# A change to a kernel

A Trainium2 kernel in raw Bass. Each change is traced through the code before it is run; then its result is given, and at the end why.

## The inputs

From the reference program:

~~~python
D_MODEL = 1024
BATCH = 1
SEQ = 256
DEPTH = 2
D_MIX = D_MODEL
GROUP_W = D_MIX // 4
HEAD_DIM = 64
GLA_HEADS = GROUP_W // HEAD_DIM
GLA_GATE_RANK = 16
GLA_GATE_NORMALIZER = 16.0
GLA_CHUNK = 64
FOX_HEADS = GROUP_W // HEAD_DIM
FOX_BLOCK = 128
SSM_HEADS = GROUP_W // HEAD_DIM
SSM_HEAD_DIM = HEAD_DIM
SSM_GROUPS = 2
SSM_STATE = 128
SSM_CONV = 4
SSM_CHUNK = 128
SSM_XBC = GROUP_W + 2 * SSM_GROUPS * SSM_STATE
SC_GROUPS = 4
SC_CONV = 3
D_FF = 2816
EPS = 1e-6
GLA_COLS = 4 * GROUP_W + GLA_GATE_RANK
FOX_COLS = 3 * GROUP_W + FOX_HEADS
SSM_COLS = GROUP_W + SSM_XBC + SSM_HEADS
SC_COLS = 3 * GROUP_W
IN_COLS = GLA_COLS + FOX_COLS + SSM_COLS + SC_COLS
NSA_HEADS = 8
NSA_KV_HEADS = 2
NSA_GROUP = NSA_HEADS // NSA_KV_HEADS
MOBA_HEADS = 8
MIX_WIDTH = (NSA_HEADS + MOBA_HEADS) * HEAD_DIM
ROT_DIM = HEAD_DIM // 4
ROPE_THETA = 500000.0
CMP_LEN = 32
CMP_STRIDE = 16
CMP_HIDDEN = 256
SLC_BLOCK = 64
SLC_TOPN = 16
WINDOW = 512
MOBA_BLOCK = 256
MOBA_TOPK = 3
def setup_inputs(seed=0):
    out = dict(first_inputs(seed))
    for name, value in second_inputs(seed + 1).items():
        if name != "x":
            out[name + "_2"] = value
    return out
def setup_inputs(seed=0):
    import zlib
    import numpy as np
    out = dict(_drawn_inputs(seed))
    spreads = {}
    factors = {'ffn1_norm': 3.231,
     'gla_b_gate': 3.86,
     'gla_norm': 8.0,
     'fox_b_forget': 2.673,
     'fox_q_norm': 6.02,
     'fox_k_norm': 7.46,
     'fox_out_norm': 4.628,
     'ssm_conv_b': 3.214,
     'ssm_norm': 4.972,
     'sc_out_norm': 5.037,
     'ffn2_norm': 5.89,
     'norm_ffn1_2': 8.0,
     'norm_mix_2': 8.0,
     'pos_ck_2': 8.0,
     'pos_cv_2': 18.985,
     'norm_ffn2_2': 8.0,
     'norm_final_2': 7.847}
    for name, (base, spread) in spreads.items():
        noise = np.random.default_rng([zlib.crc32(name.encode()), seed]).standard_normal(out[name].shape)
        drawn = base * np.exp(spread * noise) if base else spread * noise
        out[name] = jnp.asarray(drawn.astype(out[name].dtype))
    for name, factor in factors.items():
        out[name] = (out[name] * factor).astype(out[name].dtype)
    return out
~~~

## The kernel

This version passes the check below. Parts that the changes do not touch are left out, as marked.

~~~python
from contextlib import ExitStack
import numpy as np
import concourse.bass as bass
from concourse import mybir
F32 = mybir.dt.float32
F32R = mybir.dt.float32r
I32 = mybir.dt.int32
ALU = mybir.AluOpType
ACT = mybir.ActivationFunctionType
AX = mybir.AxisListType.X
P = 128
SEQ, D, FF, DEPTH = 256, 1024, 2816, 2
NT = SEQ // P
KD = D // P
GW, HD, H = 256, 64, 4
# ... lines 16 to 19 left out
RING = 6
AHEAD = 4
STEPS = FF // P
FFN_SLOTS = 3 * STEPS
# ... lines 24 to 33 left out
NCMP = 15
NCT = 16
# ... lines 36 to 47 left out
    for name, width in fields:
# ... lines 49 to 53 left out
PAR1, PAR1_W = columns([("convw", 24), ("convb", 6), ("scw", 6), ("skip", 4), ("rbias", 1), ("ralog", 1), ("gbg", 2),
                        ("fqg", HD), ("fkg", HD), ("gup", GW), ("ygain", D)])
PAR2, PAR2_W = columns([("posk", NCT), ("posv", NCT), ("ck2", 4 * HD), ("cv2", 2 * HD)])
class Turns:
    def __init__(self):
        self.of, self.count, self.fulls = {}, [0] * 8, [0] * 8
    def add(self, name, bank, by_slot=None, times=1):
        self.of[name] = (bank, self.count[bank], self.fulls[bank], by_slot)
# ... lines 62 to 81 stand in the diff
            t.add(("wo", T, half), 4 + 2 * T + half, by_slot=end if (T, half) == (NT - 1, 1) else None)
def attention_turns(t, units, s_banks, pt_banks, o_bank):
    for u in range(units + 2):
# ... lines 85 to 99 left out
    for name, bank in (("ssd_xs", 5), ("ssd_b", 6), ("rowsT", 7), ("gla_kend", 4), ("ssd_sc", 3), ("ssd_seg0", 0),
                       ("ssd_seg1", 1), ("ssd_seg2", 2), ("ssd_seg3", 7), ("gla_att0", 5), ("gla_att1", 6), ("gla_kv", 2), ("fox_q", 7), ("fox_k", 4),
                       ("ssd_st", 3), ("ssd_y", 0), ("ssd_yoff", 1), ("gla_o", 5), ("sc_t", 6)):
# ... lines 103 to 119 left out
    for name, bank in (("kc", 4), ("vc", 5), ("cmp_s", 6), ("cmp_pt", 7), ("cmp_o0", 4), ("cmp_o1", 5)):
# ... lines 121 to 127 left out
class Layer:
    def __init__(self, l, blk):
        self.l, self.blk = l, blk
        self.turns = TURNS2 if blk else TURNS1
        pos = positions(MIX2 if blk else MIX1)
# ... lines 133 to 138 stand in the diff
        b, k, _, _ = self.turns.of[name]
        return b, self.l * self.turns.count[b] + (self.blk * DEPTH * TURNS1.count[b] + k)
    def fulls(self, name):
        b, _, k, _ = self.turns.of[name]
        return self.l * self.turns.fulls[b] + (self.blk * DEPTH * TURNS1.fulls[b] + k)
    def raw_use(self, n):
        place = self.pos[n] % RING
        per = [sum(p % RING == place for p in positions(m)) for m in (MIX1, MIX2)]
        return place, self.l * per[self.blk] + (self.blk * DEPTH * per[0] + sum(p % RING == place for p in self.pos[:n]))
    def before(self, n):
        p = self.pos[n] - RING
# ... lines 150 to 156 stand in the diff
        def sem(name):
            return ctx.enter_context(nc.semaphore(name))
        raw = sb("raw", [P, RING, SLOT])
        whi = sb("whi", [P, RING, SLOT], F32R)
        wlo = sb("wlo", [P, RING, SLOT], F32R)
        x = sb("x", [P, NT, D])
# ... lines 163 to 173 stand in the diff
        mix = sb("mix", [P, MIX_W])
        bank = [ctx.enter_context(nc.psum_tensor(f"bank{b}", [P, 512], F32)) for b in range(8)]
        def c_(name):
# ... lines 177 to 181 left out
        ident = c_("ident")
# ... lines 183 to 213 left out
        s_x, s_con, s_par, s_gain, s_out = sem("x_loaded"), sem("con_loaded"), sem("par_loaded"), sem("gain_loaded"), sem("out_stored")
        s_raw = [sem(f"raw_loaded{i}") for i in range(RING)]
        hi_done = sem("hi_done")
        split_done = sem("split_done")
        slot_used = sem("slot_used")
        bank_full = [sem(f"bank_full{b}") for b in range(8)]
# ... lines 220 to 227 stand in the diff
        sm_max = sem("sm_max")
        events = {}
        def ev(name):
            if name not in events:
                events[name] = sem(name)
            return events[name]
        def wait_full(eng, L, name):
            b, _, _, by_slot = L.turns.of[name]
            if by_slot is None:
                eng.wait_ge(bank_full[b], L.fulls(name) + 1)
            else:
                eng.wait_ge(slot_used, L.slot0 + (by_slot + 1 + RING))
        def wait_drained(eng, L, name):
            b, k = L.bank(name)
            eng.wait_ge(bank_read[b], k + 2)
        def claim(pe, L, name):
# ... lines 244 to 249 stand in the diff
            ins.then_inc(bank_full[L.bank(name)[0]], 1)
        def drained(L, name, ins):
            ins.then_inc(bank_read[L.bank(name)[0]], 1)
        class Own:
            def __init__(self, eng, done, L):
                self.eng, self.done, self.L, self.n = eng, done, L, 0
            def step(self, ins):
                self.n += 1
                ins.then_inc(self.done, 1)
            def wait(self):
                self.eng.wait_ge(self.done, self.L.chain0 + self.n)
            def link(self, ins):
                self.step(ins)
                self.wait()
            def close(self):
                assert self.n <= CHAIN, self.n
                self.eng.sem_inc(self.done, CHAIN - self.n)
        def raw_of(m):
            if m in (Q0, Q1):
# ... lines 269 to 276 stand in the diff
            def snap(value):
                return value if isinstance(value, int) else sp.snap(value)
            def load(L, n, i=0):
                place, uses = L.raw_use(n)
                slot = snap(L.slot0 + n + RING * i)
# ... lines 282 to 316 stand in the diff
                layer(l, 1)
# ... lines 318 to 337 stand in the diff
                    mm = pe.matmul(out, lo, thi[:, k, :], start=False, stop=(k == KD - 1))
                mm.then_inc(slot_used, 1)
            def tm_pair(L, n, out):
                wait_slot(L, n + 1)
                for T in range(NT):
                    for k in range(KD):
# ... lines 344 to 350 left out
                        if T == NT - 1 and k % 4 == 3:
                            mm.then_inc(slot_used, 1)
            def acc_slot(L, n, ahi, alo, acc, first, last, i=0):
# ... lines 354 to 364 stand in the diff
                        pe.matmul(o, alo[:, T * P:(T + 1) * P], hi, start=False, stop=False)
                        mm = pe.matmul(o, ahi[:, T * P:(T + 1) * P], lo, start=False, stop=last)
# ... lines 367 to 385 stand in the diff
                accs = lambda T, half: ("acc", f, T, half)
# ... lines 387 to 399 stand in the diff
                    gate_up(5, 0, i + 1, i)
                    down(7, 1, i)
                    gate_up(8, 1, i + 1, i)
                    down(10, 2, i)
                down(FFN_SLOTS - 1, STEPS - 1, last=True)
            def project_out(L, first_slot):
                if L.blk:
# ... lines 407 to 418 stand in the diff
                    if u < units:
                        out = claim(pe, L, ("s", u))
# ... lines 421 to 439 left out
            def first_mixer(L):
                lrT = m1("lrT", SEQ)
                for m in range(IP1):
                    out = claim(pe, L, ("ip", m))
                    n = FFN_SLOTS + 2 * m
# ... lines 445 to 451 stand in the diff
                        wait_drained(pe, L, ("ip", ROWS))
                        pe.wait_ge(s_par, 16 * L.deep + 16)
# ... lines 454 to 589 left out
            def second_mixer(L):
# ... lines 591 to 594 left out
                for m in range(IP2 + 1):
# ... lines 596 to 599 left out
                    elif m == GATES:
                        wait_slot(L, n)
                        r = L.pos[n] % RING
                        for T in range(NT):
                            for k in range(KD):
# ... lines 605 to 607 left out
                                pe.matmul(o, ahi, hi, start=(k == 0), stop=False)
                                pe.matmul(o, alo, hi, start=False, stop=False)
# ... lines 610 to 616 stand in the diff
                for c in range(2):
                    out = claim(pe, L, ("hid", c))
                    pe.wait_ge(ev(f"blk_ready{c}"), L.one)
                    for s in range(CMP_SLOTS):
# ... lines 621 to 623 left out
                        for k in range(8):
                            step = (s % 2) * 8 + k
# ... lines 626 to 630 left out
                        mm.then_inc(slot_used, 1)
                pe.wait_ge(s_par, 16 * L.deep + 16)
# ... lines 633 to 684 left out
                attention(L, UNITS, scores, values, lambda s: m2("P", 768)[:, s * 384:(s + 1) * 384],
                          lambda s: m2("pt", 768)[:, s * 384:(s + 1) * 384])
# ... lines 687 to 692 stand in the diff
                    norm(L, 0)
                    ffn(L, 0)
# ... lines 695 to 699 left out
        def _(act):
            def split_hi(L, n, i=0):
                place, uses = L.raw_use(n)
# ... lines 703 to 747 stand in the diff
                S, pr = psum(L, ("s", u)), probs[:, s * 384:(s + 1) * 384]
                nc.scalar.activation(pr[:, 0:P], S[:, 0:P], ACT.Exp, scale=scale, bias=nm[:, 2 * s:2 * s + 1], accum_out=rows[:, u:u + 1])
                drained(L, ("s", u), nc.scalar.activation(pr[:, P:3 * P], S[:, P:3 * P], ACT.Exp, scale=scale,
                                                          bias=nm[:, 2 * s + 1:2 * s + 2], accum_out=rows[:, units + u:units + u + 1]))
            def first_mixer(L, own):
# ... lines 753 to 756 left out
                act.wait_ge(s_par, 16 * L.deep + 16)
                for m in range(IP1):
# ... lines 759 to 761 left out
                    if m <= XBC2:
                        drained(L, ("ip", m), nc.scalar.copy(xbcu[:, 2 * m:2 * m + 2, 3:3 + SEQ], out[:].rearrange("p (t n) -> p t n", t=2)))
                    elif m in (ZG, GG):
                        drained(L, ("ip", m), nc.scalar.activation(m1("siluz" if m == ZG else "silug", 512), out[:], ACT.Silu))
                    elif m in keep:
                        if m == GV:
                            nc.scalar.copy(m1("avs", 256)[0:HD, :], out[HD:2 * HD, 0:GW])
                        drained(L, ("ip", m), nc.scalar.copy(keep[m], out[:]))
                    for n in (2 * m + 4, 2 * m + 5):
                        split_hi(L, FFN_SLOTS + n)
                    if 1 <= m <= 3:
                        act.wait_ge(ev(f"conv{m - 1}"), L.one)
                        for t in (2 * m - 2, 2 * m - 1):
                            ins = nc.scalar.activation(xbcs[:, t, :], xbcs[:, t, :], ACT.Silu, bias=p1("convb")[:, t:t + 1])
                        ins.then_inc(ev(f"xbc_act{m - 1}"), 1)
# ... lines 777 to 792 left out
                    if m == FK:
# ... lines 794 to 797 left out
                        nc.scalar.activation(gd, gd, ACT.Exp, scale=1.0 / 16).then_inc(ev("gla_exp"), 1)
                def take(name, dst, src, func=None):
                    wait_full(act, L, name)
                    drained(L, name, nc.scalar.activation(dst, src, func) if func else nc.scalar.copy(dst, src))
# ... lines 802 to 806 left out
                drained(L, "gla_kend", nc.scalar.copy(kendT[0:HD, 2, :], kend[0:HD, GW:2 * GW]))
# ... lines 808 to 813 left out
                for name, c in (("gla_o", 0), ("sc_t", 3 * GW)):
                    take(name, xs[:, :, c:c + GW], psum(L, name)[:].rearrange("p (t n) -> p t n", t=NT))
                for u in range(H):
# ... lines 817 to 823 stand in the diff
                nc.scalar.preload_act_table_set("exp_and_others")
                kx = m2("kx", 1024).rearrange("p (c g n) -> p c g n", c=2, g=2)
                keep = {VSW: m2("vsw", 512), MV0: m2("mv", 1024)[:, 0:512], MV1: m2("mv", 1024)[:, 512:1024]}
                for m in range(IP2 + 1):
                    out = psum(L, ("ip", m))
                    wait_full(act, L, ("ip", m))
                    if m == KVC:
                        src = out[:].rearrange("p (c n) -> p c n", c=2)
                        for g in range(2):
                            nc.scalar.copy(kx[0:HD, :, g, :], src[HD * g:HD * g + HD, :, :])
                            ins = nc.scalar.copy(kx[HD:P, :, g, 0:SEQ - 1], src[HD * g:HD * g + HD, :, 1:SEQ])
                        drained(L, ("ip", m), ins)
                    elif m in ROPED:
                        if m in (MQ1, MK0, MK1):
                            wait_drained(act, L, ("rot", {MQ1: KSW, MK0: MQ0, MK1: MQ1}[m]))
                        drained(L, ("ip", m), nc.scalar.copy(raw_of(m), out[:]))
                    elif m == GATES:
                        drained(L, ("ip", m), nc.scalar.activation(m2("gex", 64), out[:, 0:64], ACT.Exp, scale=-1.0))
                    else:
                        drained(L, ("ip", m), nc.scalar.copy(keep[m], out[:]))
                    for n in (2 * m + 4, 2 * m + 5) if m != GATES else (2 * m + 4,):
                        split_hi(L, FFN_SLOTS + n)
                for c in range(2):
                    act.wait_ge(ev(f"blk{c}"), L.one)
                    nc.scalar.copy(hhi[:, c * 480:(c + 1) * 480], m2("blk", 960)[:, c * 480:(c + 1) * 480]).then_inc(ev(f"blk_hi{c}"), 1)
# ... lines 849 to 851 left out
                for c in range(2):
                    act.wait_ge(ev(f"gelu_in{c}"), L.one)
                    nc.scalar.activation(m2("he", 64), m2("hu", 64), ACT.Exp, scale=-2.0 * (2.0 / np.pi) ** 0.5).then_inc(ev(f"gelu_e{c}"), 1)
# ... lines 855 to 857 left out
                nc.scalar.activation(m2("cs", 256), m2("cs", 256), ACT.Exp, scale=SCALE).then_inc(ev("cmp_exp"), 1)
                wait_full(act, L, "cmp_pt")
                drained(L, "cmp_pt", nc.scalar.copy(m2("cpT", 256), psum(L, "cmp_pt")[:, 0:256]))
# ... lines 861 to 863 left out
            act.wait_ge(s_x, 16)
            for n in range(AHEAD):
                split_hi(Layer(0, 0), n)
            for blk, mixer in enumerate((first_mixer, second_mixer)):
                with act.Fori(0, DEPTH) as l:
# ... lines 869 to 872 left out
                    norm(L, 1)
                    mixer(L, own)
# ... lines 875 to 941 stand in the diff
                wait_full(dve, L, ("s", u))
                S = psum(L, ("s", u))
                own.step(dve.tensor_reduce(mx[:, 2 * s:2 * s + 1], S[:, 0:P], AX, ALU.max))
                own.link(dve.tensor_reduce(mx[:, 2 * s + 1:2 * s + 2], S[:, P:3 * P], AX, ALU.max))
                dve.tensor_scalar(nm[:, 2 * s:2 * s + 2], mx[:, 2 * s:2 * s + 2], -scale, None, ALU.mult).then_inc(sm_max, 1)
            def keep_turned(L, u, pt):
                wait_full(dve, L, ("pt", u))
# ... lines 949 to 955 stand in the diff
            def bc(ap, shape):
                return ap.to_broadcast(shape)
            def convolve(own, dst, src, weights, taps):
                for k in range(taps):
                    for t, d in enumerate(dst):
                        s, w = src[t][:, k:k + SEQ], weights[:, t * taps + k:t * taps + k + 1]
                        if k == 0:
                            ins = dve.tensor_scalar(d, s, w, None, ALU.mult)
                        else:
                            ins = dve.scalar_tensor_tensor(d, s, w, d, ALU.mult, ALU.add)
# ... lines 966 to 970 left out
            def first_mixer(L, own):
# ... lines 972 to 980 left out
                dve.wait_ge(s_par, 16 * L.deep + 16)
                for m in range(IP1):
                    if m == ROWS:
                        wait_full(dve, L, ("ip", ROWS))
                        dve.tensor_copy(m1("lrT", SEQ)[0:16, :], rows_bank[0:16, 0:SEQ])
                        drained(L, ("ip", ROWS), dve.tensor_scalar(ru, rows_bank[:, SEQ:2 * SEQ], p1("rbias"), sel[:, 0:1], ALU.add, ALU.mult))
                    if m == DV:
# ... lines 988 to 990 left out
                        drained(L, ("ip", DV), dve.tensor_tensor(dcu[:, :, 2:2 + SEQ], m1("dc", 512).rearrange("p (t n) -> p t n", t=2),
# ... lines 992 to 1002 left out
                    if m == GQ:
# ... lines 1004 to 1017 left out
                        for i, name in enumerate(("FR", "DL", "DR")):
                            ins = dve.tensor_scalar(m1(name, SEQ), rcs, sel[:, 1 + 2 * i:2 + 2 * i], sel[:, 2 + 2 * i:3 + 2 * i], ALU.mult, ALU.add)
# ... lines 1020 to 1041 left out
                    if m == FV:
# ... lines 1043 to 1047 left out
                        rstd = inverse_root(own, stat[:, 160:176], 16, HD)
# ... lines 1049 to 1150 left out
            def second_mixer(L, own):
# ... lines 1152 to 1191 left out
                    dve.tensor_tensor(hlo[:, c * 480:(c + 1) * 480], m2("blk", 960)[:, c * 480:(c + 1) * 480],
                                      hhi[:, c * 480:(c + 1) * 480].bitcast(F32), ALU.subtract).then_inc(ev(f"blk_ready{c}"), 1)
# ... lines 1194 to 1198 left out
                for c in range(2):
# ... lines 1200 to 1213 left out
                    else:
                        for t in range(2):
# ... lines 1216 to 1218 left out
                            ins = dve.tensor_tensor(dst, a, b, ALU.mult)
# ... lines 1220 to 1234 left out
                drained(L, "cmp_s", dve.tensor_tensor(cs.rearrange("p (g n) -> p g n", n=16), s3, bc(cmx.unsqueeze(2), [P, 16, 16]), ALU.subtract))
# ... lines 1236 to 1246 left out
                for T in range(NT):
                    wait_full(dve, L, f"cmp_o{T}")
                    drained(L, f"cmp_o{T}", dve.tensor_tensor(
# ... lines 1250 to 1254 left out
                for u in range(UNITS + 3):
# ... lines 1256 to 1259 left out
                    if u >= 3 and (u - 3) % 4 == 3:
# ... lines 1261 to 1268 left out
                        for T in range(NT):
                            dst = t4[:, T] if kind < 2 else y4[:, T, 8 + h0:12 + h0, :]
                            ins = dve.tensor_tensor(dst, o4[:, T], bc(fac[:, T, :].unsqueeze(2), [P, 4, HD]), ALU.mult)
                        drained(L, ("o", q), ins)
                        if kind < 2:
                            wait_drained(dve, L, ("o", q))
                            yp = xs[:, :, h0 * HD:(h0 + 4) * HD]
                            own.step(dve.tensor_tensor(yp, yp, otmp.rearrange("p (t n) -> p t n", t=NT), ALU.add))
# ... lines 1277 to 1283 stand in the diff
            dve.wait_ge(s_x, 16)
            for n in range(AHEAD):
                split_lo(Layer(0, 0), n)
            for blk, mixer in enumerate((first_mixer, second_mixer)):
                with dve.Fori(0, DEPTH) as l:
# ... lines 1289 to 1292 left out
                    norm(L, own, 1)
                    mixer(L, own)
                    norm(L, own, 2)
# ... lines 1296 to 1302 stand in the diff
        con[:, CON[name][0]:CON[name][1]] = value
    p, c = np.arange(P)[:, None], np.arange(P)[None, :]
# ... lines 1305 to 1315 left out
        for row, factor, shift in picks:
# ... lines 1317 to 1322 left out
    n, T = np.arange(16)[None, None, None, :], np.arange(NT)[None, :, None, None]
# ... lines 1324 to 1327 left out
    cos, sin, turn = np.ones((P, SEQ), np.float32), np.zeros((P, SEQ), np.float32), np.zeros((P, P), np.float32)
# ... lines 1329 to 1376 left out
def second_mixer_slots(w_in, w_ck1, w_cv1, w_out):
# ... lines 1378 to 1388 left out
    for w in (w_ck1, w_cv1):
        for s in range(CMP_SLOTS):
            t, half = s // 2, s % 2
# ... lines 1392 to 1406 left out
def replicated(row):
    return np.broadcast_to(row, (P,) + row.shape)
def first_parameters(a, l):
    par = np.zeros((P, PAR1_W), np.float32)
# ... lines 1411 to 1429 left out
def second_parameters(a, l):
    par = np.zeros((P, PAR2_W), np.float32)
    for name, source in (("posk", "pos_ck_2"), ("posv", "pos_cv_2")):
# ... lines 1433 to 1436 left out
    return par
def kernel(**inputs):
    import concourse.bacc as bacc
# ... lines 1440 to 1450 stand in the diff
    }
    nc = bacc.Bacc("TRN2", target_bir_lowering=False, num_devices=1)
    args = [nc.dram_tensor(f"in_{name}_dram", array.shape, F32, kind="ExternalInput").ap() for name, array in arrays.items()]
    out_d = nc.dram_tensor("out_0_dram", (P, NT, D), F32, kind="ExternalOutput").ap()
# ... lines 1455 to 1457 left out
~~~

## The check

Each version is built for the chip and then run in the instruction-level simulator with its race detector on. The run must end, and the outputs must be finite and agree with the reference within bounds. A version can fail by a data race, a semaphore race, a deadlock, NaN or inf, wrong values, a read of memory that it has not written, or a refusal by the build. The simulator fills memory that was never written with NaN and refuses most reads of bytes that still belong to an earlier tile.

## Change 1, to the kernel above

~~~diff
--- before.py
+++ after.py
@@ -62,20 +62,19 @@
         self.count[bank] += times
         self.fulls[bank] += by_slot is None
 def norm_turns(t, w):
-    for T in range(NT):
-        for j in range(2):
-            t.add(("norm", w, T, j), 2 * T + j)
+    for j in range(KD // 2):
+        t.add(("norm", w, j), j)
 def ffn_turns(t, f, mixer):
     for s in range(2):
         t.add(("gu", f, s), s, by_slot=-1, times=STEPS // 2)
+    t.add(("R", f), 2)
     end = FFN_SLOTS - 1 + f * (FFN_SLOTS + mixer)
     for T in range(NT):
         for half in range(2):
             t.add(("acc", f, T, half), 4 + 2 * T + half, by_slot=end if (T, half) == (NT - 1, 1) else None)
 def out_turns(t, mixer):
-    for T in range(NT):
-        for j in range(2):
-            t.add(("yT", T, j), 2 * T + j)
+    for j in range(KD // 2):
+        t.add(("yT", j), j)
     end = FFN_SLOTS + mixer - 1
     for T in range(NT):
         for half in range(2):
@@ -133,6 +132,7 @@
         self.pos = pos + [pos[-1] + 1 + n for n in range(AHEAD)]
         self.one = l + 1
         self.deep = l + blk * DEPTH
+        self.each = self.deep + 1
         self.slot0 = l * (LAYER2 if blk else LAYER1) + blk * DEPTH * LAYER1
         self.chain0 = self.deep * CHAIN
     def bank(self, name):
@@ -150,7 +150,7 @@
         while p >= 0 and p not in self.pos:
             p -= RING
         return self.pos.index(p) if p >= 0 else p
-def build(nc, x_d, w_d, gain_d, par1_d, par2_d, con_d, out_d):
+def build(nc, x_d, w_d, gain_d, last_gain_d, par1_d, par2_d, con_d, out_d):
     with ExitStack() as ctx:
         def sb(name, shape, dt=F32):
             return ctx.enter_context(nc.sbuf_tensor(name, shape, dt))
@@ -163,11 +163,13 @@
         xs = sb("xs", [P, NT, D])
         thi = sb("thi", [P, KD, SEQ], F32R)
         tlo = sb("tlo", [P, KD, SEQ], F32R)
-        gain = sb("gain", [P, D])
+        gain = sb("gain", [P, 3 * KD])
+        ones = sb("ones", [P, P])
+        diag = sb("diag", [P, SEQ])
+        root = sb("root", [P, SEQ])
         par = sb("par", [P, max(PAR1_W, PAR2_W)])
         con = sb("con", [P, CON_W])
-        sg = sb("sg", [P, 2, SEQ])
-        hf = sb("hf", [P, 2, SEQ])
+        gu = sb("gu", [P, 2, 2, SEQ])
         hhi = sb("hhi", [P, 2 * NCT * 2 * NCMP], F32R)
         hlo = sb("hlo", [P, 2 * NCT * 2 * NCMP], F32R)
         stat = sb("stat", [P, 256])
@@ -220,8 +222,10 @@
         bank_read = [sem(f"bank_read{b}") for b in range(8)]
         sq_done = sem("sq_done")
         xs_ready = sem("xs_ready")
+        ones_set = sem("ones_set")
         thi_done = sem("thi_done")
         sg_done = sem("sg_done")
+        hf_done = sem("hf_done")
         hhi_done = sem("hhi_done")
         h_ready = sem("h_ready")
         act_own, dve_own = sem("act_own"), sem("dve_own")
@@ -244,6 +248,14 @@
             b, k = L.bank(name)
             pe.wait_ge(bank_read[b], k + 1)
             return bank[b]
+        def updated(eng, L, w, T, half):
+            if w == 0:
+                b, k = L.bank(("acc", 0, T, half))
+                eng.wait_ge(bank_read[b], k + 1)
+            else:
+                wait_drained(eng, L, ("acc", 0, T, half) if w == 1 else ("wo", T, half))
+        def gain_of(L, w, k):
+            return gain[:, w * KD + k:w * KD + k + 1]
         def psum(L, name):
             return bank[L.bank(name)[0]]
         def full(L, name, ins):
@@ -269,8 +281,6 @@
                 return m2("qraw", 1024)[:, (m - Q0) * 512:(m - Q0 + 1) * 512]
             s = [KSW, MQ0, MQ1, MK0, MK1].index(m) % 2
             return m2("rtmp", 1024)[:, s * 512:(s + 1) * 512]
-        def quarter(j, T):
-            return slice(4 * j, 4 * j + 4), slice(T * P, (T + 1) * P)
         block = ctx.enter_context(nc.Block())
         @block.sync
         def _(sp):
@@ -282,35 +292,33 @@
                 free = snap(L.slot0 + (L.before(n) + 1 + RING) + RING * i)
                 sp.wait_ge(split_done, free)
                 sp.dma_start(raw[:, place, :], w_d[bass.ds(slot, 1)].rearrange("a p n -> (a p) n")).then_inc(s_raw[place], 16)
-            def load_gain(L, w):
-                row = snap(L.deep * 3 + w)
-                used = snap((L.deep * 3 + w) * NT + NT)
-                sp.wait_ge(xs_ready, used)
-                sp.dma_start(gain[:], gain_d[bass.ds(row, 1)].rearrange("a p n -> (a p) n")).then_inc(s_gain, 16)
             def layer(l, blk):
                 L = Layer(l, blk)
                 mixer = MIX2 if blk else MIX1
-                load_gain(L, 0)
                 row = snap(l + 0)
-                done = snap(L.deep * 3 * NT + NT)
-                sp.wait_ge(xs_ready, done)
+                done = snap(L.slot0 + RING)
+                sp.wait_ge(slot_used, done)
                 src, width = (par2_d, PAR2_W) if blk else (par1_d, PAR1_W)
                 sp.dma_start(par[:, 0:width], src[bass.ds(row, 1)].rearrange("a p n -> (a p) n")).then_inc(s_par, 16)
                 with sp.Fori(0, FFN_SLOTS // RING) as i:
                     for n in range(RING):
                         load(L, n, i)
-                load_gain(L, 1)
                 for n in range(FFN_SLOTS, FFN_SLOTS + mixer):
                     load(L, n)
-                load_gain(L, 2)
                 with sp.Fori(0, FFN_SLOTS // RING) as i:
                     for n in range(RING):
                         load(L, FFN_SLOTS + mixer + n, i)
+                row = snap(L.deep + 1)
+                b, k = L.bank(("norm", 2, KD // 2 - 1))
+                used = snap(k + 2)
+                sp.wait_ge(bank_read[b], used)
+                sp.dma_start(gain[:], gain_d[bass.ds(row, 1)].rearrange("a p n -> (a p) n")).then_inc(s_gain, 16)
             def last_uses(last, place):
                 return (sum(p % RING == place for p in positions(MIX1)) + sum(p % RING == place for p in positions(MIX2))) * DEPTH \
                     + sum(p % RING == place for p in last.pos[:TAIL])
             sp.dma_start(x[:], x_d).then_inc(s_x, 16)
             sp.dma_start(con[:], con_d).then_inc(s_con, 16)
+            sp.dma_start(gain[:], gain_d[0]).then_inc(s_gain, 16)
             with sp.Fori(0, DEPTH) as l:
                 layer(l, 0)
             with sp.Fori(0, DEPTH) as l:
@@ -318,20 +326,24 @@
             last = Layer(DEPTH, 1)
             for n in range(TAIL):
                 load(last, n)
-            load_gain(last, 0)
-            sp.wait_ge(xs_ready, 2 * DEPTH * 3 * NT + NT + NT)
+            sp.wait_ge(slot_used, last.slot0 + RING)
+            sp.dma_start(par[:, 0:D], last_gain_d).then_inc(s_par, 16)
+            sp.wait_ge(xs_ready, NT)
             sp.dma_start(out_d, xs[:]).then_inc(s_out, 16)
             sp.wait_ge(s_out, 16)
+            sp.wait_ge(s_gain, 16 * (2 * DEPTH + 1))
             for place in range(RING):
                 sp.wait_ge(s_raw[place], 16 * last_uses(last, place))
         @block.tensor
         def _(pe):
             def wait_slot(L, n, i=0):
                 pe.wait_ge(split_done, L.slot0 + (n + 1 + RING) + RING * i)
-            def fm_tile(L, n, out, i=0):
+            def fm_tile(L, n, out, i=0, fresh=None):
                 wait_slot(L, n, i)
                 r = L.pos[n] % RING
                 for k in range(KD):
+                    if fresh is not None and k % 2 == 0:
+                        wait_drained(pe, L, ("norm", fresh, k // 2))
                     hi, lo = whi[:, r, k * P:(k + 1) * P], wlo[:, r, k * P:(k + 1) * P]
                     pe.matmul(out, hi, thi[:, k, :], start=(k == 0), stop=False)
                     pe.matmul(out, hi, tlo[:, k, :], start=False, stop=False)
@@ -354,11 +366,11 @@
                 wait_slot(L, n, i)
                 r = L.pos[n] % RING
                 if first:
+                    for half in range(2):
+                        for T in range(NT):
+                            claim(pe, L, acc(T, half))
+                for half in range(2):
                     for T in range(NT):
-                        for half in range(2):
-                            claim(pe, L, acc(T, half))
-                for T in range(NT):
-                    for half in range(2):
                         o = psum(L, acc(T, half))[:]
                         hi, lo = whi[:, r, half * 512:(half + 1) * 512], wlo[:, r, half * 512:(half + 1) * 512]
                         pe.matmul(o, ahi[:, T * P:(T + 1) * P], hi, start=first, stop=False)
@@ -367,19 +379,22 @@
                         if last and (T, half) != (NT - 1, 1):
                             full(L, acc(T, half), mm)
                 mm.then_inc(slot_used, 1)
-            def turn_tiles(L, names, source):
-                for j, name in enumerate(names):
-                    out = claim(pe, L, name)
-                    for c in range(4):
-                        mm = pe.transpose(out[:, c * P:(c + 1) * P], source[:, (4 * j + c) * P:(4 * j + c + 1) * P], ident)
-                    full(L, name, mm)
+            def turn_pair(L, name, j, source):
+                out = claim(pe, L, name)
+                for c in range(2):
+                    for T in range(NT):
+                        k = 2 * j + c
+                        mm = pe.transpose(out[:, c * SEQ + T * P:c * SEQ + (T + 1) * P], source[:, T, k * P:(k + 1) * P], ident)
+                full(L, name, mm)
             def norm(L, w):
-                for T in range(NT):
-                    pe.wait_ge(xs_ready, L.deep * (3 * NT) + (w * NT + T + 1 + NT))
-                    turn_tiles(L, [("norm", w, T, j) for j in range(2)], xs[:, T, :])
-                for T in range(NT):
-                    for j in range(2):
-                        wait_drained(pe, L, ("norm", w, T, j))
+                if w == 1:
+                    for T in range(NT):
+                        pe.wait_ge(ev(f"scaled{T}"), L.each)
+                for j in range(KD // 2):
+                    if w != 1 and j % 2 == 0:
+                        for T in range(NT):
+                            updated(pe, L, w, T, j // 2)
+                    turn_pair(L, ("norm", w, j), j, x if w != 1 else xs)
             def ffn(L, f):
                 base = f * (FFN_SLOTS + (MIX2 if L.blk else MIX1))
                 steps0 = (2 * L.deep + f) * STEPS
@@ -387,13 +402,16 @@
                 def gate_up(n, s, turn, i=0):
                     b, k = L.bank(("gu", f, s))
                     pe.wait_ge(bank_read[b], k + turn + 1)
-                    fm_tile(L, base + n, bank[b][:, 0:SEQ], i)
+                    fm_tile(L, base + n, bank[b][:, 0:SEQ], i, fresh=2 * f if n == 0 else None)
                     fm_tile(L, base + n + 1, bank[b][:, SEQ:2 * SEQ], i)
                 def down(n, step, i=0, first=False, last=False):
                     pe.wait_ge(h_ready, steps0 + step + 1 + 2 * i)
                     c = (step % 2) * SEQ
                     acc_slot(L, base + n, hhi[:, c:c + SEQ], hlo[:, c:c + SEQ], accs, first, last, i)
                 gate_up(0, 0, 0)
+                out = claim(pe, L, ("R", f))
+                pe.wait_ge(ev("diag_ready"), 2 * L.deep + f + 1)
+                full(L, ("R", f), pe.matmul(out[:, 0:SEQ], ones[:], diag[:], start=True, stop=True))
                 gate_up(2, 1, 0)
                 down(4, 0, first=True)
                 with pe.Fori(0, STEPS // 2 - 1) as i:
@@ -407,12 +425,11 @@
                     wait_drained(pe, L, ("o", UNITS // 4 - 1))
                 else:
                     pe.wait_ge(ev("y_ready"), L.one)
-                for T in range(NT):
-                    turn_tiles(L, [("yT", T, j) for j in range(2)], xs[:, T, :])
-                for T in range(NT):
-                    for j in range(2):
-                        wait_drained(pe, L, ("yT", T, j))
+                for j in range(KD // 2):
+                    turn_pair(L, ("yT", j), j, xs)
                 for k in range(KD):
+                    if k % 2 == 0:
+                        wait_drained(pe, L, ("yT", k // 2))
                     acc_slot(L, first_slot + k, thi[:, k, :], tlo[:, k, :], lambda T, half: ("wo", T, half), k == 0, k == KD - 1)
             def attention(L, units, scores, values, probs, turned):
                 for u in range(units + 2):
@@ -445,7 +462,7 @@
                     if m in (ZG, GG, FQ, FK, GV, FV):
                         tm_pair(L, n, out)
                     else:
-                        fm_tile(L, n, out[:, 0:SEQ])
+                        fm_tile(L, n, out[:, 0:SEQ], fresh=1 if m == 0 else None)
                         fm_tile(L, n + 1, out[:, SEQ:2 * SEQ])
                     if m == GK:
                         out = claim(pe, L, "gla_z")
@@ -610,7 +627,7 @@
                                 mm = pe.matmul(o, ahi, lo, start=False, stop=(k == KD - 1))
                         mm.then_inc(slot_used, 1)
                     else:
-                        fm_tile(L, n, out[:, 0:SEQ])
+                        fm_tile(L, n, out[:, 0:SEQ], fresh=1 if m == 0 else None)
                         fm_tile(L, n + 1, out[:, SEQ:2 * SEQ])
                     if m - 1 in ROPED:
                         rotate(m - 1)
@@ -687,6 +704,8 @@
                 project_out(L, FFN_SLOTS + 2 * IP2 + 1 + 2 * CMP_SLOTS)
             pe.sem_inc(slot_used, RING)
             pe.wait_ge(s_con, 16)
+            pe.wait_ge(s_x, 16)
+            pe.wait_ge(ones_set, 1)
             for blk, mixer in enumerate((first_mixer, second_mixer)):
                 with pe.Fori(0, DEPTH) as l:
                     L = Layer(l, blk)
@@ -703,45 +722,53 @@
                 act.wait_ge(s_raw[place], 16 * uses + 16 * i + 16)
                 act.wait_ge(slot_used, L.slot0 + (L.before(n) + 1 + RING) + RING * i)
                 nc.scalar.copy(whi[:, place, :], raw[:, place, :]).then_inc(hi_done, 1)
-            def quarters(L, q, name):
+            def squares(L, w, half):
                 for T in range(NT):
-                    for j in range(2):
-                        wait_full(act, L, name(T, j))
-                        k, t = quarter(j, T)
-                        nc.scalar.copy(thi[:, k, t], psum(L, name(T, j))[:].rearrange("p (k n) -> p k n", k=4)).then_inc(thi_done, 1)
-            def squares(L, w):
-                for T in range(NT):
-                    for half in range(2):
-                        if w == 0:
-                            b, k = L.bank(("acc", 0, T, half))
-                            act.wait_ge(bank_read[b], k + 1)
-                        else:
-                            wait_drained(act, L, ("acc", 0, T, half) if w == 1 else ("wo", T, half))
-                    nc.scalar.activation(xs[:, T, :], x[:, T, :], ACT.Square, accum_out=stat[:, P + T:P + T + 1]).then_inc(sq_done, 1)
+                    updated(act, L, w, T, half)
+                    h = slice(half * 512, half * 512 + 512)
+                    c = P + NT * half + T
+                    nc.scalar.activation(xs[:, T, h], x[:, T, h], ACT.Square, accum_out=stat[:, c:c + 1]).then_inc(sq_done, 1)
             def norm(L, w):
-                squares(L, w)
-                quarters(L, (0, 1, 3)[w], lambda T, j: ("norm", w, T, j))
+                act.wait_ge(s_gain, 16 * L.deep + 16)
+                squares(L, w, 0)
+                if w == 1:
+                    squares(L, w, 1)
+                    for n in range(FFN_SLOTS + 1, FFN_SLOTS + AHEAD):
+                        split_hi(L, n)
+                    act.wait_ge(ev("root_ready"), L.each)
+                    nc.scalar.activation(xs[:, 1, :], x[:, 1, :], ACT.Copy, scale=stat[:, 33:34]).then_inc(ev("scaled1"), 1)
+                for j in range(KD // 2):
+                    wait_full(act, L, ("norm", w, j))
+                    for c in range(2):
+                        k = 2 * j + c
+                        nc.scalar.activation(thi[:, k, :], psum(L, ("norm", w, j))[:, c * SEQ:(c + 1) * SEQ], ACT.Copy,
+                                             scale=gain_of(L, w, k)).then_inc(thi_done, 1)
+                if w != 1:
+                    squares(L, w, 1)
             def ffn(L, f):
                 base = f * (FFN_SLOTS + (MIX2 if L.blk else MIX1))
+                steps0 = (2 * L.deep + f) * STEPS
                 nc.scalar.preload_act_table_set("silu_and_others")
-                def step(s, turn, n, up, i=0, last=False):
+                def step(s, j, turn, n, i=0, last=False):
                     c = s * SEQ
                     b, k = L.bank(("gu", f, s))
-                    act.wait_ge(slot_used, L.slot0 + (base + up + 1 + RING) + RING * i)
-                    nc.scalar.activation(sg[:, s, :], bank[b][:, 0:SEQ], ACT.Silu).then_inc(sg_done, 1)
+                    act.wait_ge(bank_read[b], k + turn + 2)
+                    nc.scalar.activation(gu[:, s, 0, :], gu[:, s, 0, :], ACT.Silu).then_inc(sg_done, 1)
                     if not last:
                         split_hi(L, base + n, i)
-                    act.wait_ge(bank_read[b], k + turn + 2)
-                    nc.scalar.copy(hhi[:, c:c + SEQ], hf[:, s, :]).then_inc(hhi_done, 1)
-                    for m in range(0 if last else 1, 3):
+                    act.wait_ge(hf_done, steps0 + (j + 1) + 2 * i)
+                    nc.scalar.copy(hhi[:, c:c + SEQ], gu[:, s, 1, :]).then_inc(hhi_done, 1)
+                    for m in (1, 2) if not last else ():
                         split_hi(L, base + n + m, i)
-                step(0, 0, 4, 1)
-                step(1, 0, 7, 3)
+                wait_full(act, L, ("R", f))
+                drained(L, ("R", f), nc.scalar.copy(root[:], psum(L, ("R", f))[:, 0:SEQ]))
+                step(0, 0, 0, 4)
+                step(1, 1, 0, 7)
                 with act.Fori(0, STEPS // 2 - 2) as i:
-                    step(0, i + 1, 10, 6, i)
-                    step(1, i + 1, 13, 9, i)
+                    step(0, 2, i + 1, 10, i)
+                    step(1, 3, i + 1, 13, i)
                 for s in range(2):
-                    step(s, STEPS // 2 - 1, 3 * (STEPS - 2 + s) + 4, 3 * (STEPS - 2 + s), last=(s == 1))
+                    step(s, STEPS - 2 + s, STEPS // 2 - 1, 3 * (STEPS - 2 + s) + 4, last=(s == 1 and f == 0))
             def exps(L, u, scale, rows, units, probs, per_layer, nm):
                 s = u % 2
                 act.wait_ge(sm_max, L.blk * DEPTH * H + L.l * per_layer + (u + 1))
@@ -817,7 +844,9 @@
                     exps(L, u, 1.0, m1("rowsum", 8), H, m1("P", 768), H, m1("nm", 4))
                 finish(L, FFN_SLOTS + MIX1)
             def finish(L, end):
-                quarters(L, 2, lambda T, j: ("yT", T, j))
+                for j in range(KD // 2):
+                    wait_full(act, L, ("yT", j))
+                    nc.scalar.copy(thi[:, 2 * j:2 * j + 2, :], psum(L, ("yT", j))[:].rearrange("p (k n) -> p k n", k=2)).then_inc(thi_done, 1)
                 for n in range(end - 4, end + AHEAD):
                     split_hi(L, n)
             def second_mixer(L, own):
@@ -875,67 +904,92 @@
                     norm(L, 2)
                     ffn(L, 1)
                     own.close()
-            squares(Layer(DEPTH, 1), 0)
+            for half in range(2):
+                squares(Layer(DEPTH, 1), 0, half)
         @block.vector
         def _(dve):
             def split_lo(L, n, i=0):
                 place, _ = L.raw_use(n)
                 dve.wait_ge(hi_done, L.slot0 + (n + 1) + RING * i)
                 dve.tensor_tensor(wlo[:, place, :], raw[:, place, :], whi[:, place, :].bitcast(F32), ALU.subtract).then_inc(split_done, 1)
-            def quarters(L, q, name):
-                for T in range(NT):
-                    for j in range(2):
-                        k, t = quarter(j, T)
-                        dve.wait_ge(thi_done, 16 * L.deep + (4 * q + 2 * T + j + 1))
-                        drained(L, name(T, j), dve.tensor_tensor(tlo[:, k, t], psum(L, name(T, j))[:].rearrange("p (k n) -> p k n", k=4),
-                                                                 thi[:, k, t].bitcast(F32), ALU.subtract))
-            def inverse_root(own, sums, n, count):
+            def inverse_root(own, sums, n, count, ready=None):
                 v, y, t, vh = (stat[:, 32 * i:32 * i + n] for i in range(4))
                 own.link(dve.tensor_scalar(v, sums, 1.0 / count, EPS, ALU.mult, ALU.add))
                 own.step(dve.tensor_scalar(vh, v, -0.5, None, ALU.mult))
                 own.link(dve.tensor_scalar(t.bitcast(I32), v.bitcast(I32), 1, None, ALU.logical_shift_right))
                 own.link(dve.tensor_scalar(y.bitcast(I32), t.bitcast(I32), -1.0, float(0x5f3759df), ALU.mult, ALU.add))
-                for _ in range(3):
+                for step in range(3):
                     own.link(dve.tensor_tensor(t, y, y, ALU.mult))
                     own.link(dve.tensor_tensor(t, t, vh, ALU.mult))
-                    own.link(dve.scalar_tensor_tensor(y, t, 1.5, y, ALU.add, ALU.mult))
+                    ins = dve.scalar_tensor_tensor(y, t, 1.5, y, ALU.add, ALU.mult)
+                    if step == 2 and ready is not None:
+                        ins.then_inc(ready, 1)
+                        dve.wait_ge(ready, own.L.each)
+                    else:
+                        own.link(ins)
                 return y
-            def scale_x(L, own, w):
-                dve.wait_ge(sq_done, L.deep * (3 * NT) + (w * NT + NT))
-                rstd = inverse_root(own, stat[:, P:P + NT], NT, D)
-                dve.wait_ge(s_gain, L.deep * 48 + (16 * w + 16))
-                for T in range(NT):
-                    dve.scalar_tensor_tensor(xs[:, T, :], x[:, T, :], rstd[:, T:T + 1], gain[:], ALU.mult, ALU.mult).then_inc(xs_ready, 1)
+            def roots(L, own, w, ready=None):
+                dve.wait_ge(sq_done, L.deep * (6 * NT) + (w + 1) * 2 * NT)
+                sums = stat[:, P:P + NT]
+                own.link(dve.tensor_tensor(sums, sums, stat[:, P + NT:P + 2 * NT], ALU.add))
+                return inverse_root(own, sums, NT, D, ready)
+            def remainders(L, w):
+                for j in range(KD // 2):
+                    dve.wait_ge(thi_done, 28 * L.deep + ((0, 8, 20)[w] + 2 * j + 2))
+                    for c in range(2):
+                        k = 2 * j + c
+                        ins = dve.scalar_tensor_tensor(tlo[:, k, :], psum(L, ("norm", w, j))[:, c * SEQ:(c + 1) * SEQ], gain_of(L, w, k),
+                                                       thi[:, k, :].bitcast(F32), ALU.mult, ALU.subtract)
+                    drained(L, ("norm", w, j), ins)
             def norm(L, own, w):
-                scale_x(L, own, w)
-                quarters(L, (0, 1, 3)[w], lambda T, j: ("norm", w, T, j))
+                if w == 1:
+                    rstd = roots(L, own, w, ev("root_ready"))
+                    dve.tensor_scalar(xs[:, 0, :], x[:, 0, :], rstd[:, 0:1], None, ALU.mult).then_inc(ev("scaled0"), 1)
+                    remainders(L, w)
+                    for n in range(FFN_SLOTS + 1, FFN_SLOTS + AHEAD):
+                        split_lo(L, n)
+                else:
+                    remainders(L, w)
+                    rstd = roots(L, own, w)
+                    for T in range(NT):
+                        ins = dve.tensor_scalar(diag[:, T * P:(T + 1) * P], ident, rstd[:, T:T + 1], None, ALU.mult)
+                    ins.then_inc(ev("diag_ready"), 1)
             def add_to_x(L, name, factor):
-                for T in range(NT):
-                    for half in range(2):
+                for half in range(2):
+                    for T in range(NT):
                         wait_full(dve, L, name(T, half))
                         part = x[:, T, half * 512:(half + 1) * 512]
                         drained(L, name(T, half), dve.scalar_tensor_tensor(part, psum(L, name(T, half))[:], factor, part, ALU.mult, ALU.add))
             def ffn(L, f):
                 base = f * (FFN_SLOTS + (MIX2 if L.blk else MIX1))
                 steps0 = (2 * L.deep + f) * STEPS
-                def step(s, j, n, i=0, last=False):
+                def step(s, j, n, up, i=0, last=False):
                     c = s * SEQ
                     b = L.bank(("gu", f, s))[0]
-                    dve.wait_ge(sg_done, steps0 + (j + 1) + 2 * i)
-                    dve.tensor_tensor(hf[:, s, :], sg[:, s, :], bank[b][:, SEQ:2 * SEQ], ALU.mult).then_inc(bank_read[b], 1)
+                    dve.wait_ge(slot_used, L.slot0 + (base + up + 1 + RING) + RING * i)
+                    dve.tensor_tensor(gu[:, s], bank[b][:].rearrange("p (c n) -> p c n", c=2), root[:].unsqueeze(1).to_broadcast([P, 2, SEQ]),
+                                      ALU.mult).then_inc(bank_read[b], 1)
                     if not last:
                         split_lo(L, base + n, i)
+                    dve.wait_ge(sg_done, steps0 + (j + 1) + 2 * i)
+                    dve.tensor_tensor(gu[:, s, 1, :], gu[:, s, 0, :], gu[:, s, 1, :], ALU.mult).then_inc(hf_done, 1)
+                    for m in (1, 2) if not last else ():
+                        if m == 2:
+                            remainder(s, j, c, i)
+                        split_lo(L, base + n + m, i)
+                    if last:
+                        remainder(s, j, c, i)
+                def remainder(s, j, c, i):
                     dve.wait_ge(hhi_done, steps0 + (j + 1) + 2 * i)
-                    dve.tensor_tensor(hlo[:, c:c + SEQ], hf[:, s, :], hhi[:, c:c + SEQ].bitcast(F32), ALU.subtract).then_inc(h_ready, 1)
-                    for m in range(0 if last else 1, 3):
-                        split_lo(L, base + n + m, i)
-                step(0, 0, 4)
-                step(1, 1, 7)
+                    dve.tensor_tensor(hlo[:, c:c + SEQ], gu[:, s, 1, :], hhi[:, c:c + SEQ].bitcast(F32), ALU.subtract).then_inc(h_ready, 1)
+                wait_drained(dve, L, ("R", f))
+                step(0, 0, 4, 1)
+                step(1, 1, 7, 3)
                 with dve.Fori(0, STEPS // 2 - 2) as i:
-                    step(0, 2, 10, i)
-                    step(1, 3, 13, i)
+                    step(0, 2, 10, 6, i)
+                    step(1, 3, 13, 9, i)
                 for s in range(2):
-                    step(s, STEPS - 2 + s, 3 * (STEPS - 2 + s) + 4, last=(s == 1))
+                    step(s, STEPS - 2 + s, 3 * (STEPS - 2 + s) + 4, 3 * (STEPS - 2 + s), last=(s == 1 and f == 0))
                 add_to_x(L, lambda T, half: ("acc", f, T, half), 0.5)
             def maxima(L, own, u, scale, mx, nm):
                 s = u % 2
@@ -949,7 +1003,11 @@
                 s = u % 2
                 drained(L, ("pt", u), dve.tensor_copy(pt[:, s * 384:(s + 1) * 384], psum(L, ("pt", u))[:, 0:384]))
             def finish(L, end):
-                quarters(L, 2, lambda T, j: ("yT", T, j))
+                for j in range(KD // 2):
+                    pair = slice(2 * j, 2 * j + 2)
+                    dve.wait_ge(thi_done, 28 * L.deep + (16 + j + 1))
+                    drained(L, ("yT", j), dve.tensor_tensor(tlo[:, pair, :], psum(L, ("yT", j))[:].rearrange("p (k n) -> p k n", k=2),
+                                                            thi[:, pair, :].bitcast(F32), ALU.subtract))
                 for n in range(end - 4, end + AHEAD):
                     split_lo(L, n)
                 add_to_x(L, lambda T, half: ("wo", T, half), 1.0)
@@ -1277,7 +1335,7 @@
                             own.wait()
                 finish(L, FFN_SLOTS + MIX2)
             dve.sem_inc(split_done, RING)
-            dve.sem_inc(xs_ready, NT)
+            dve.memset(ones[:], 1.0).then_inc(ones_set, 1)
             for b in range(8):
                 dve.sem_inc(bank_read[b], 1)
             dve.wait_ge(s_con, 16)
@@ -1296,7 +1354,10 @@
                     ffn(L, 1)
                     own.close()
             last = Layer(DEPTH, 1)
-            scale_x(last, Own(dve, dve_own, last), 0)
+            rstd = roots(last, Own(dve, dve_own, last), 0)
+            dve.wait_ge(s_par, 16 * 2 * DEPTH + 16)
+            for T in range(NT):
+                dve.scalar_tensor_tensor(xs[:, T, :], x[:, T, :], rstd[:, T:T + 1], par[:, 0:D], ALU.mult, ALU.mult).then_inc(xs_ready, 1)
 def constants():
     con = np.zeros((P, CON_W), np.float32)
     def put(name, value):
@@ -1440,11 +1501,13 @@
     from concourse.bass_utils import run_bass_kernel_spmd
     a = {name: np.asarray(value) for name, value in inputs.items()}
     gains = [a[n][l] for l in range(DEPTH) for n in ("ffn1_norm", "mix_norm", "ffn2_norm")]
-    gains += [a[n][l] for l in range(DEPTH) for n in ("norm_ffn1_2", "norm_mix_2", "norm_ffn2_2")] + [a["norm_final_2"]]
+    gains += [a[n][l] for l in range(DEPTH) for n in ("norm_ffn1_2", "norm_mix_2", "norm_ffn2_2")]
     arrays = {
         "x": np.ascontiguousarray(a["x"][0].reshape(NT, P, D).transpose(1, 0, 2)),
         "w": stream(a),
-        "gain": np.stack([replicated(g) for g in gains]),
+        "gain": np.concatenate([np.stack(gains).reshape(2 * DEPTH, 3 * KD, P).transpose(0, 2, 1),
+                                np.zeros((1, P, 3 * KD), np.float32)]),
+        "last_gain": np.ascontiguousarray(replicated(a["norm_final_2"])),
         "par1": np.stack([first_parameters(a, l) for l in range(DEPTH)]),
         "par2": np.stack([second_parameters(a, l) for l in range(DEPTH)]),
         "con": constants(),
~~~

### Trace

1. The diff, hunk by hunk.
 - `norm_turns`, `out_turns`: four turns per norm, on banks 0 to 3. `ffn_turns` adds ("R", f) on bank 2.
 - `Layer` gains `each`; `build` gains `last_gain_d`.
 - SBUF: `gain` becomes [P, 24]; `ones`, `diag`, `root` and `gu` are added; `sg` and `hf` go.
 - Semaphores `ones_set`, `hf_done` are new. Helpers `updated`, `gain_of` are new; `quarter` goes.
 - Sync queue: `load_gain` goes; the `par` load now waits on `slot_used`; one gain load sits at the layer's end; the tail loads `par` with the last gain.
 - Tensor queue: `fm_tile` gets `fresh`; `acc_slot` goes half by half; `turn_pair`, a new `norm`, and the R matmul.
 - Scalar queue: `squares` by halves, a new `norm`, a new order in `step`, `finish` by pairs.
 - Vector queue: `roots`, `remainders`, a new `step`, the final scaling. The host packs `gain` and `last_gain`.

2. Space and operands. Per partition, 4096 + 2048 + 2048 bytes go (`gain`, `sg`, `hf`), and 96 + 512 + 1024 + 1024 + 4096 come, so use shrinks. The R matmul reads `ones` and `diag` from SBUF and writes 256 fp32 columns of one bank. The `gu` product takes one PSUM tensor and `root` from SBUF, which is legal.

3. Counts. `sq_done`: each norm makes 2 halves × 2 tiles = 4, three norms 12 = `6 * NT`. `thi_done`: 8 + 8 + 4 + 8 = 28, offsets 0, 8, 16, 20. `diag_ready`: two a layer, waited at `2 * L.deep + f + 1`. `s_gain`: one load at start plus one per layer, 5 in all, and `gain` has 5 rows. These agree.

4. Is R's data ready and protected? `diag` is written after `roots`, and `pe.wait_ge(ev("diag_ready"), ...)` precedes the matmul. `claim` for R waits for norm j = 2 on bank 2 to be read. `root` is copied by the scalar queue, and the vector queue executes `wait_drained(dve, L, ("R", f))`. The next overwrite of `diag` follows that wait on the same queue; the next overwrite of `root` follows a `diag_ready` that comes after the old reads. That closes both directions.

5. Can norm 0 read a half of x that is still being added to? `add_to_x` now finishes half 0 for both tiles first. Pairs j = 0, 1 read columns 0 to 511 after `updated(..., 0)`, and j = 2 follows `updated(..., 1)`. The columns are disjoint.

6. Norm 1: squares fill `xs`; `roots` waits for `sq_done`; tile 1 is rewritten after `root_ready` and tile 0 on the vector queue after its own wait on the same semaphore. The transposes wait for `scaled0` and `scaled1`. Columns 32 and 33 of `stat` hold the roots, which matches `scale=stat[:, 33:34]`.

7. The first FFN steps in layer 0. Slots 0 to 3 are split in advance. Step 0: the vector queue waits for slot 1 used, multiplies, splits 4; the scalar queue applies Silu, splits 4, waits for `hf_done`, copies `hhi`, splits 5 and 6. The vector remainder comes between its splits 5 and 6, so `h_ready` rises and `down(4, 0)` runs. Split 6 needs slot 0 free, already so. A middle step, j = 2: `up` = 6, slots 10 to 12 reuse places of 4 to 6, which precede gate_up's next pair. No cycle.

8. The last steps, j = 20 and 21. For j = 20, n = 64: slots base + 64, 65 and 66 are split, 66 being in the last trip of `for m in (1, 2)`. For f = 0, slot 66 is the mixer's first slot, loaded by the same sync layer without a further wait. Slots 67 to 69 move to `norm(L, 1)`, where both queues split them. Closed for f = 0.

9. For f = 1, base + 66 is slot `2 * FFN_SLOTS + mixer`, which is slot 0 of the next layer. `self.pos` is extended by `AHEAD` for exactly this purpose. Who loads it? The sync layer's last loop is `load(L, FFN_SLOTS + mixer + n, i)` for 11 × 6 = 66 slots, ending at base + 65. Slot 0 of the next layer is therefore loaded only by the next trip of `layer`.

10. That next trip now begins with `done = snap(L.slot0 + RING)` and `sp.wait_ge(slot_used, done)`, before any `load`. Slot n counts as used at `slot0 + n + 1 + RING`, since the tensor queue first does `pe.sem_inc(slot_used, RING)`. So `slot0 + RING` means that every slot of the previous layer is used, base + 65 among them. The removed wait was on `xs_ready` for the previous layer's third norm, satisfied before that FFN began.

11. Does the tensor queue reach base + 65 without slot 0 of the next layer? Its use is `down(FFN_SLOTS - 1, STEPS - 1, last=True)`, which waits for `h_ready` at `steps0 + 22`. That needs `hhi_done` of step 21, which needs the scalar queue's `step` for j = 21. On that queue, `split_hi(L, base + 66)` of step 20 comes earlier, and its first wait is `act.wait_ge(s_raw[place], 16 * uses + 16 * i + 16)`, for the unissued load. Vector step 20 also stops at `split_lo` of 66, on `hi_done`.

12. The cycle at the end of layer 0 of the first block: sync waits for slot base + 65 used; tensor waits for `h_ready` of step 21; vector waits for `hi_done` of slot 66; scalar waits for `s_raw` of slot 66; that load stands behind the sync wait. `slot_used` is one short of `LAYER1 + RING`. Can the first trip hide it? There `slot0` is 0, and the wait for 6 is met at once, so layer 0 does run up to here. `LAYER1` is defined in a left-out line, but `slot` indexes the weight stream by `slot0 + n`, and `by_slot` counts to `2 * FFN_SLOTS + mixer - 1`, so the stride is the layer's slot count.

13. Remaining places. The gain load waits for bank 3's norm 2 turn to be read, which happens before this FFN ends. The final `par` load has its wait after the `TAIL` loads, so slots needed in advance are loaded there; only the trips of `layer` have the wait in front.

14. Weighing. Spaces, counts and the data orders traced close. The cycle of step 12 does not depend on timing: the second sync trip must pass a wait whose fulfilment needs a load behind it. The forecast is a deadlock at the end of the first layer.

Verdict before the run: it deadlocks (chance of passing: 4 in 100).

### Result

The version deadlocked.

~~~text
DeadlockException: Deadlock detected!
simulate(): machine quiescent with 6 timeline(s) still parked — deadlock:
  Core 0: SP waits for PE, PE waits for DVE, DVE waits for ACT, ACT waits for SP.
  The program has branches, so an instruction said to be still to come may never run.
  Core 0: SP is stuck at I-10306 (FusedRegOps, just before kernel.py:302): slot_used (Sem113) is 175 and must be >= 176. PE I-1135 (Matmult, kernel.py:350) adds 1 on each pass of its loop, and PE is stuck in that loop at I-3103; 124 more instructions would add to it.
  Core 0: PE is stuck at I-3103 (RegisterAlu, just before kernel.py:376): h_ready (Sem137) is 43 and must be >= 44. DVE I-7714 (TensorTensor, kernel.py:984) adds 1 on each pass of its loop, and DVE is stuck in that loop at I-8838; 23 more instructions would add to it.
  Core 0: DVE is stuck at I-8838 (TensorTensor, kernel.py:914): hi_done (Sem111) is 170 and must be >= 171. ACT I-5582 (TensorCopy, kernel.py:724) adds 1 on each pass of its loop, and ACT is stuck in that loop at I-6459; 148 more instructions would add to it.
  Core 0: ACT is stuck at I-6459 (RegisterAlu, just before kernel.py:724): raw_loaded0 (Sem105) is 448 and must be >= 464. SP I-88 (DMACopy, kernel.py:294) adds 16 on each pass of its loop, and SP is stuck in that loop at I-10306; 16 more instructions would add to it.
  Core 0: PL is stuck at I-10303 (EventSemaphore): barrier_Pool_Activation_PE_DVE_SP_gather (Sem96) is 0 and must be >= 4. SP I-10300 (Drain) would add 1, but comes 340 instructions after I-10306, where SP is stuck; 3 more instructions would add to it.
~~~

## Trying a fix

Step 12 found this cycle: SP's slot_used 175 of 176, PE's h_ready 43 of 44, DVE's hi_done 170 of 171 and ACT's raw_loaded0 448 of 464 are its four waits. The par wait must stand behind the loads that the previous FFN needs ahead.

~~~diff
--- before.py
+++ after.py
@@ -296,4 +296,7 @@
                 L = Layer(l, blk)
                 mixer = MIX2 if blk else MIX1
+                with sp.Fori(0, FFN_SLOTS // RING) as i:
+                    for n in range(RING):
+                        load(L, n, i)
                 row = snap(l + 0)
                 done = snap(L.slot0 + RING)
@@ -301,7 +304,4 @@
                 src, width = (par2_d, PAR2_W) if blk else (par1_d, PAR1_W)
                 sp.dma_start(par[:, 0:width], src[bass.ds(row, 1)].rearrange("a p n -> (a p) n")).then_inc(s_par, 16)
-                with sp.Fori(0, FFN_SLOTS // RING) as i:
-                    for n in range(RING):
-                        load(L, n, i)
                 for n in range(FFN_SLOTS, FFN_SLOTS + mixer):
                     load(L, n)
~~~

Slots 0 to 3 of the next layer can now load before slot_used reaches the boundary. The par load keeps its wait, so old readers stay protected, and it precedes the mixer's loads and s_par waits. Its wait needs only the previous layer's uses, which no longer need anything behind it. Counts and space are unchanged. The risk is a second fault in later layers or the second block, which the deadlock kept from running. Chance of passing: 86 in 100.

The patched version passed the check.

The run confirms the cure: all four layers, both blocks and the final scaling end within bounds, so the feared second fault did not show. The patched version was not run on a chip. The patch keeps the `slot_used` wait and the whole change, and gives up only an early `par` load, now behind 66 slot loads. The tail already has its wait after its `TAIL` loads and needs no mending.

## Why change 1 failed

The rule is in the code: the sync queue issues in order, so a load behind a wait cannot help to fulfil that wait. Before the change the wait stood in the same place, but its event, the previous layer's third norm, came before the FFN that needs the prefetch. A chip would hang too; the Trainium skill's page on debugging hangs lists unsatisfiable semaphore waits as a cause (not run).

The trace in hindsight. The forecast of the trace was right, and steps 9 to 12 decided it. Step 12 inferred the stride `LAYER1` from printed uses because its definition is left out; 176 − 6 = 170 in the message settles it. Steps 2 to 7 check lines that the patched version leaves as they were, and it passes with them. Step 8 holds for the change as run; the patch puts the `par` wait before the load of slot 66, and that wait needs only the previous layer's uses.

To carry over. When a wait on a load queue is retargeted to a later event, list the loads queued behind it and check whether that event itself needs one of them, above all where a loop prefetches across trips: trace the second trip, since the first may meet the wait at once.
